# A change to a kernel

A Trainium2 kernel in raw Bass. Each change is traced through the code before it is run; then its result is given, and at the end why.

## The inputs

From the reference program:

~~~python
D_MODEL = 1024
BATCH = 1
SEQ = 512
DEPTH = 1
HEAD_DIM = 64
ROPE_THETA = 10000.0
EPS = 1e-6
ATTN_SCALE = HEAD_DIM ** -0.5
Q_BLOCK = 128
DSA_HEADS = 8
DSA_Q_RANK = 256
DSA_KV_RANK = 128
IDX_HEADS = 8
IDX_DIM = 64
IDX_SCALE = IDX_HEADS ** -0.5 * IDX_DIM ** -0.5
DSA_TOPK_MAX = 256
NSA_HEADS = 8
NSA_KV_HEADS = 2
NSA_GROUP = NSA_HEADS // NSA_KV_HEADS
CMP_BLOCK = 32
CMP_STRIDE = 16
SLC_BLOCK = 64
SLC_COUNT = 16
WINDOW = 512
FORCE_BONUS = 1e4
MIX_WIDTH = DSA_HEADS * HEAD_DIM + NSA_HEADS * HEAD_DIM
IN_SIZES = (DSA_Q_RANK, DSA_KV_RANK, IDX_DIM, IDX_HEADS,
            NSA_HEADS * HEAD_DIM, 3 * 2 * NSA_KV_HEADS * HEAD_DIM, NSA_HEADS * 3)
IN_WIDTH = sum(IN_SIZES)
MEM_LEN = 256
XATTN_HEADS = 4
XATTN_HEAD_DIM = 128
D_FF = 4 * D_MODEL
GRID_W = 64
CTX_LEN = 256
N_ADA = 6
HG_HEADS = 8
HG_DK = 128
HG_DV = 128
HG_CHUNK = 64
CONV_CH = 1024
CONV_K = 31
ATT_HEADS = 8
ATT_KV_HEADS = 4
ATT_GROUP = ATT_HEADS // ATT_KV_HEADS
HEAD_DIM_2 = 128
PEER_HEADS = 8
def setup_inputs(seed=0):
    out = dict(first_inputs(seed))
    for name, value in second_inputs(seed + 1).items():
        if name != "x":
            out[name + "_2"] = value
    return out
def setup_inputs(seed=0):
    import zlib
    import numpy as np
    out = dict(_drawn_inputs(seed))
    spreads = {}
    factors = {'dsa_ckv_g': 4.19,
     'dsa_qn_g': 6.202,
     'dsa_kn_g': 6.979,
     'nsa_qn_g': 6.222,
     'nsa_kn_g': 5.336,
     'norm2_g': 7.792,
     'mem_norm_g': 5.128,
     'xq_norm_g': 7.234,
     'xk_norm_g': 7.205,
     'norm3_g': 4.834,
     'conv_b_2': 60.778,
     'conv_ln_g_2': 19.187,
     'conv_ln_b_2': 19.49,
     'att_qn_g_2': 11.268}
    for name, (base, spread) in spreads.items():
        noise = np.random.default_rng([zlib.crc32(name.encode()), seed]).standard_normal(out[name].shape)
        drawn = base * np.exp(spread * noise) if base else spread * noise
        out[name] = __import__('jax').numpy.asarray(drawn.astype(out[name].dtype))
    for name, factor in factors.items():
        out[name] = (out[name] * factor).astype(out[name].dtype)
    return out
~~~

## The kernel

This version passes the check below. Parts that the changes do not touch are left out, as marked.

~~~python
from contextlib import ExitStack
import itertools
import numpy as np
import concourse.bass as bass
from concourse import mybir
F32 = mybir.dt.float32
U32 = mybir.dt.uint32
U8 = mybir.dt.uint8
ALU = mybir.AluOpType
ACT = mybir.ActivationFunctionType
AX = mybir.AxisListType.X
EPS = 1e-6
# ... lines 13 to 30 left out
class Line:
    def __init__(self, sem):
        self.sem, self.n, self.total, self.named = sem, 0, 1, {}
    def step(self, *name):
        self.n += 1
        if name:
            self.named[name] = self.n
        return self.sem, 1
    def at(self, *name):
        return self.sem, self.named.get(name, 1) if not self.known else self.named[name]
    def end(self):
        return self.sem, self.total
    def own(self, e):
        if self.n:
            e.wait_ge(self.sem, self.n)
# ... lines 46 to 54 left out
    P = property(lambda self: self.line("tensor"))
    A = property(lambda self: self.line("scalar"))
    V = property(lambda self: self.line("vector"))
# ... lines 58 to 65 left out
def drain(g, n):
    for _ in range(n):
        if next(g, 0) == 0:
            return
def build(nc, d, out):
    ctx = ExitStack()
    with ctx:
        def sem(name):
            return ctx.enter_context(nc.semaphore(name))
        NF = 52700
        A = ctx.enter_context(nc.sbuf_tensor("arena", [128, NF], F32))
        LM = ctx.enter_context(nc.sbuf_tensor("lmask", [128, 15 * 128], U8))
        PS = ctx.enter_context(nc.psum_tensor("ps", [128, 8, 512], F32))
        stages = []
        def stage(name):
            stages.append(Stage(name, sem))
            return stages[-1]
        BANKS = tuple(range(8))
        user, turn, where = {}, {}, {}
        def bank(t, which, line, *name):
            k = turn.get(which, 0)
            turn[which] = k + 1
            b = which[k % len(which)]
            if b in user:
                t.wait_ge(*user[b][0].at(*user[b][1]))
            user[b] = (line, name)
            where[line, name] = b
            return b
# ... lines 94 to 101 stand in the diff
                 + [("w_hg", 0), ("w_hg", 1)] + [("w_in2", c) for c in (16, 17, 14, 15)]
                 + [("w_cv", 0), ("w_cv", 1)]
                 + [(n + again, c) for again in ("", "+") for n, m in (("w_at", 2), ("w_o2", 2), ("w_pq", 4)) for c in range(m)])
        slot_sem = [sem(f"s_weights{i}") for i in range(NSLOT)]
        used = {}
        def panel(name, c=0):
            k = ORDER.index((name, c))
            n = 8 * 224 if (name, c) == ("w_in", 3) else 4096
            return A[:, (k % NSLOT) * 4096:(k % NSLOT) * 4096 + n]
        def w3(name, c=0, k=8):
            return panel(name, c).rearrange("p (k n) -> p k n", k=k)
        def loaded(name, c=0):
            k = ORDER.index((name, c))
            n = sum(ORDER[j][0] != "scratch" for j in range(k % NSLOT, k + 1, NSLOT))
            return slot_sem[k % NSLOT], 16 * n
        def done(name, c, line):
            used[name, c] = (line.sem, line.n)
# ... lines 119 to 122 left out
        def take(n):
            o = top[0]
            top[0] += n
            assert top[0] <= NF, top[0]
            return A[:, o:o + n]
# ... lines 128 to 130 left out
        HT = HTf.rearrange("p (k n) -> p k n", k=8)
        CTf = take(2048)
        CT = CTf.rearrange("p (k n) -> p k n", k=8)
# ... lines 134 to 138 left out
        MOD = MODf.rearrange("p (f r) -> p f r", r=2)
# ... lines 140 to 155 left out
        def wait_all(e, *lines):
            for x in lines:
                e.wait_ge(*x.end())
        def turned(t, ps, src):
            return t.transpose(ps, src, ID[0:src.shape[0], 0:src.shape[0]])
        def trans_tensor(t, st, tag, xn, nt, nk=8, flip=0):
# ... lines 162 to 166 left out
        def trans_scalar(a, st, tag, dst, nt, nk=8, flip=0, g=None):
# ... lines 168 to 173 left out
        def trans_vector(v, st, tag, dst, nt, nk=8, flip=0, g=None):
# ... lines 175 to 182 left out
        def mm_tok(t, b, hT, nk, w, n, i):
            for k in range(nk):
                x = t.matmul(PS[:, b, 0:n], hT[:, k, i * 128:(i + 1) * 128], w[:, k, :], start=k == 0, stop=k == nk - 1)
            return x
        def mm_feat(t, b, hT, nk, w, f, n):
            for k in range(nk):
                x = t.matmul(PS[:, b, 0:n], w[:, k, f * 128:(f + 1) * 128], hT[:, k, 0:n], start=k == 0, stop=k == nk - 1)
            return x
# ... lines 191 to 193 left out
        PJ = PJf.rearrange("p (i n) -> p i n", i=4)
# ... lines 195 to 388 left out
        lt = stage("latent")
# ... lines 390 to 481 left out
        cm = stage("compress")
# ... lines 483 to 487 left out
            cm.V.own(v).tensor_scalar(MODf[:, 16:32], MODf[:, 16:32], 1.0, None, ALU.add).then_inc(*cm.V.step("mod"))
# ... lines 489 to 600 left out
        def memory_tensor(t):
            for _ in range(5):
                yield
            t.wait_ge(*me.V.at("xn", 1))
            for k in range(8):
                b = bank(t, (6, 7), me.A, "mt", k)
                for i in range(2):
                    x = turned(t, PS[:, b, 128 * i:128 * i + 128], ME[:, i, 128 * k:128 * k + 128])
                x.then_inc(*me.P.step("mt", k))
                yield
            t.wait_ge(*me.A.at("mt", 7))
            for n in ("w_xk", "w_xv"):
                t.wait_ge(*loaded(n))
                for i in range(2):
                    b = bank(t, (6, 7), me.A, n, i)
                    mm_tok(t, b, MT, 8, w3(n), 512, i).then_inc(*me.P.step(n, i))
                    if i:
                        done(n, 0, me.P)
                    yield
            for _ in range(4):
                yield
            t.wait_ge(*me.V.at("hn", "k"))
            for h in range(4):
                b = bank(t, (6, 7), me.A, "kt", h)
                for i in range(2):
                    x = turned(t, PS[:, b, 128 * i:128 * i + 128], KX[:, i, 128 * h:128 * h + 128])
                x.then_inc(*me.P.step("kt", h))
                done("scratch", 0, me.P)
                yield
        def memory_scalar(a):
            a.wait_ge(s_me, 16)
            a.wait_ge(*before_slot("scratch"))
            for i in range(2):
                me.A.own(a).activation(MSQ, ME[:, i, :], ACT.Square, accum_out=STM[:, i:i + 1]).then_inc(*me.A.step("sq", i))
                yield
            for _ in range(3):
                yield
            for k in range(8):
                a.wait_ge(*me.P.at("mt", k))
                a.activation(MT[:, k, :], PS[:, held(me.A, "mt", k), 0:256], ACT.Copy, scale=pr("nm")[:, k:k + 1]
                             ).then_inc(*me.A.step("mt", k))
                yield
            for n, buf in (("w_xk", KX), ("w_xv", VX)):
                for i in range(2):
                    a.wait_ge(*me.P.at(n, i))
                    a.activation(buf[:, i, :], PS[:, held(me.A, n, i), :], ACT.Copy).then_inc(*me.A.step(n, i))
                    yield
            for _ in range(4):
                yield
            for h in range(4):
                a.wait_ge(*me.P.at("kt", h))
                a.activation(KXT[:, h, :], PS[:, held(me.A, "kt", h), 0:256], ACT.Copy).then_inc(*me.A.step("kt", h))
                yield
        def memory_vector(v):
            yield
            yield
            v.wait_ge(*me.A.at("sq", 1))
            v.tensor_scalar(STM[:, 4:6], STM[:, 0:2], 1.0 / 1024, EPS, ALU.mult, ALU.add).then_inc(*me.V.step("var"))
            yield
            v.wait_ge(*me.G.at("rstd"))
            for i in range(2):
                v.tensor_scalar(ME[:, i, :], ME[:, i, :], STM[:, 4 + i:5 + i], None, ALU.mult).then_inc(*me.V.step("xn", i))
                yield
            for _ in range(12):
                yield
            v.wait_ge(*me.A.at("w_xv", 1))
            yield from head_norm_vector(v, me, "k", KXf, 8, 128, pr("xkn"), MSQ, STM)
            for _ in range(4):
                yield
        def memory_gpsimd(g):
# ... lines 671 to 675 left out
            for _ in range(14):
                yield
# ... lines 678 to 690 stand in the diff
                        w = min(512, u["S"] - c)
                        x = t.matmul(PS[:, b + c // 512, 0:w], u["q"], u["k"][:, c:c + w], start=True, stop=True)
                    x.then_inc(*st.P.step("s", j))
                jj = j - lag
# ... lines 695 to 703 left out
                jj = j - lag - 1
                if 0 <= jj < n:
# ... lines 706 to 708 left out
                    for a, vv in enumerate(u["v"]):
                        y = t.matmul(PS[:, b, 0:vv.shape[-1]], u_turned[st, jj][:, a * 128:a * 128 + 128], vv, start=a == 0,
                                     stop=a == len(u["v"]) - 1)
                    y.then_inc(*st.P.step("pv", jj))
# ... lines 713 to 719 stand in the diff
            for j in range(n + lag + 1):
                jj = j - lag
                if 0 <= jj < n:
# ... lines 723 to 725 left out
                    for c in range(0, nb, 4):
                        w = min(4, nb - c)
                        a.wait_ge(*st.P.at("t", jj, c))
                        a.activation(u_turned[st, jj][:, c * 128:(c + w) * 128], PS[:, held(st.A, "pt", jj, c), 0:w * 128], ACT.Copy
                                     ).then_inc(*st.A.step("pt", jj, c))
                if j < n:
                    u, r, x = units[j], rows[j % 4], u_probs[st, j]
                    a.wait_ge(*st.V.at("max", j))
                    if u["mask"] is not None:
                        a.activation(x, x, ACT.Exp, bias=r[:, 1:2], scale=-1.0, accum_out=r[:, 2:3]).then_inc(*st.A.step("exp", j))
                    else:
                        a.activation(x, scores(j, u, lag), ACT.Exp, bias=r[:, 1:2], accum_out=r[:, 2:3]).then_inc(*st.A.step("exp", j))
# ... lines 738 to 746 left out
        def soft_vector(v, st, units, lag, rows, nsb, hook=None):
            n = len(units)
            for j in range(n + lag + 1):
                if j < n:
# ... lines 751 to 755 left out
                        st.V.own(v).tensor_tensor_reduce(x, scores(j, u, lag), u["mask"], -u["scale"], 3.0e38, ALU.add, ALU.min, r[:, 1:2]
                                                         ).then_inc(*st.V.step("free", j))
                    else:
                        st.V.own(v).tensor_reduce(r[:, 1:2], scores(j, u, lag), AX, ALU.max, negate=True).then_inc(*st.V.step("free", j))
# ... lines 760 to 766 left out
                        st.V.own(v).tensor_tensor(r[:, 3:4], u["part"], r[:, 3:4], ALU.mult).then_inc(*st.V.step())
# ... lines 768 to 840 left out
        def before_vector(v, qt):
# ... lines 842 to 866 left out
            mc = rep(cs("mc")[:, 32 * qt:32 * qt + 32], 4)
# ... lines 868 to 875 left out
            at1.V.own(v).tensor_tensor(s3, s3, bc(SM[:, 0:8], 32), ALU.subtract).then_inc(*at1.V.step("cx", qt))
# ... lines 877 to 916 left out
        for qt in range(4):
            S, qs = (qt + 1) * 128, slice(qt * 128, qt * 128 + 128)
            for h in range(8):
                hs = slice(64 * (h % 2), 64 * (h % 2) + 64)
                units1.append(dict(q=T[hs, h // 2, qs], k=T[hs, 12, :], S=S, mask=MKS[qt % 2][:, 0:S] if qt else causal(0), scale=SCALE,
                                   v=[VD[:, a, :] for a in range(qt + 1)], out=o_dsa(qt, h), by="A", part=None))
                for br, kk, vv in ((1, 14, 1352), (2, 16, 1608)):
                    vo = vv + 64 * (h // 4)
                    units1.append(dict(q=T[hs, 8 + h // 2, qs], k=T[hs, kk + h // 4, :], S=S, mask=causal(qt), scale=SCALE,
# ... lines 926 to 945 stand in the diff
        def attn_scalar(a):
            wait_all(a, lt.V, lt.P, cm.V, cm.P, lp.V)
# ... lines 948 to 964 stand in the diff
        ST2 = A[:, BASE + 4096:BASE + 4160]
        def pn_tensor(t, st, src, nk, ws, dst):
            def turn_tile(i):
                t.wait_ge(*st.V.at("xn", i))
                for k in (0, 4):
                    b = bank(t, BANKS, st.V, "n", i, k)
                    for a in range(4):
                        x = turned(t, PS[:, b, a * 128:(a + 1) * 128], XN2[:, i, (k + a) * 128:(k + a + 1) * 128])
                    x.then_inc(*st.P.step("n", i, k))
            for i in range(4):
                for c, (name, cc, w) in enumerate(ws):
                    b = bank(t, BANKS, st.V, "x", i, c)
                    t.wait_ge(*loaded(name, cc))
                    mm_tok(t, b, src, nk, w, 512, i).then_inc(*st.P.step("x", i, c))
# ... lines 979 to 1012 left out
            pn_tensor(t, ow, OT, 8, [("w_out", c, w3("w_out", c)) for c in range(2)], HT)
# ... lines 1014 to 1026 left out
        def xattn_tensor(t):
# ... lines 1028 to 1034 left out
            t.wait_ge(*loaded("w_xq"))
            for i in range(4):
                b = bank(t, BANKS, xa.A, "q", i)
                mm_tok(t, b, HT, 8, w3("w_xq"), 512, i).then_inc(*xa.P.step("q", i))
# ... lines 1039 to 1048 left out
        def xattn_scalar(a):
# ... lines 1050 to 1053 left out
            for i in range(4):
                a.wait_ge(*xa.P.at("q", i))
                a.activation(QX[:, i, :], PS[:, held(xa.A, "q", i), :], ACT.Copy).then_inc(*xa.A.step("q", i))
# ... lines 1057 to 1061 left out
        def xattn_gpsimd(g):
            for i in range(4):
                drain(head_norm_gpsimd(g, xa, i, 4, ST2), 10)
        def xattn_vector(v):
            for i in range(4):
                v.wait_ge(*xa.A.at("q", i))
                drain(head_norm_vector(v, xa, i, QX[:, i, :], 4, 128, pr("xqn"), SQf[:, 0:512], ST2), 10)
            soft_vector(v, xa, units2, 2, RW2, 4)
            trans_vector(v, xa, "ot", OXT, 4, nk=4)
        xo = stage("xo")
# ... lines 1072 to 1086 stand in the diff
            b = bank(t, (0, 1, 2, 3), ff.A if k % 2 else ff.V, tag, k)
            for i in range(nt):
                x = turned(t, PS[:, b, i * 128:(i + 1) * 128], src[:, i, k * 128:(k + 1) * 128])
            x.then_inc(*ff.P.step(tag, k))
        def modulated_scalar(a, nt, dst, r, tag, k):
            if k % 2:
                a.wait_ge(*ff.P.at(tag, k))
                a.activation(dst[:, k, :], PS[:, held(ff.A, tag, k), 0:128 * nt], ACT.Identity, scale=MOD[:, 8 + k, r:r + 1],
                             bias=MOD[:, k, r:r + 1]).then_inc(*ff.A.step(tag, k))
        def modulated_vector(v, nt, dst, r, tag, k):
            if not k % 2:
                v.wait_ge(*ff.P.at(tag, k))
                v.tensor_scalar(dst[:, k, :], PS[:, held(ff.V, tag, k), 0:128 * nt], MOD[:, 8 + k, r:r + 1], MOD[:, k, r:r + 1], ALU.mult,
                                ALU.add).then_inc(*ff.V.step(tag, k))
        def ffn_tensor(t):
            wait_all(t, xo.V)
            for c in range(8):
                t.wait_ge(*loaded("w_ff_in", c))
                for a in range(4):
                    b = bank(t, BANKS, ff.A, "h", 4 * c + a)
                    mm_feat(t, b, HT, 8, w3("w_ff_in", c), a, 512).then_inc(*ff.P.step("h", 4 * c + a))
                done("w_ff_in", c, ff.P)
            t.wait_ge(*ff.V.at("h", 31))
            for c in range(2):
                for kk in range(4):
                    if c == 1 and kk == 2:
# ... lines 1113 to 1121 stand in the diff
                        if kk == 0:
                            bank(t, (4 * c + i,), ff.V, "y", c, i)
                        for k in range(8):
                            x = t.matmul(PS[:, 4 * c + i, :], AT[:, 8 * kk + k, 128 * i:128 * i + 128], w[:, k, :],
                                         start=kk == 0 and k == 0, stop=kk == 3 and k == 7)
                        x.then_inc(*ff.P.step("y", c, kk, i))
                    done("w_ff_out", 4 * c + kk, ff.P)
            t.wait_ge(*ff.V.at("y", 1, 3))
            for k in range(4, 8):
                modulated_tensor(t, X, 4, "mx", k)
        def ffn_scalar(a):
            for f in range(32):
                a.wait_ge(*ff.P.at("h", f))
# ... lines 1135 to 1142 stand in the diff
            def add_x(c):
                for i in range(4):
# ... lines 1145 to 1148 left out
                v.wait_ge(*ff.A.at("h", f))
                v.tensor_tensor(AT[:, f, :], AT[:, f, :], AT[:, f, :], ALU.mult).then_inc(*ff.V.step("h", f))
# ... lines 1151 to 1158 stand in the diff
        top[0] = BASE
        W0 = top[0]
# ... lines 1161 to 1164 left out
        GD = nc.dram_tensor("aside", (NA, 128, 2048), F32, kind="Internal").ap()
        s_gd = [sem(f"s_gd{j}") for j in range(NA)]
        STG = A[:, NF - 1024:NF]
        asd = stage("aside")
        def aside_tensor(t):
            for j, f in enumerate(ASIDE):
                t.wait_ge(*loaded("w_in2", f))
# ... lines 1172 to 1202 left out
        V = take(2048).rearrange("p (i n) -> p i n", i=4)
        TFo = top[0]
        TF = take(2048)
        KDT = [take(512) for _ in range(2)]
        STt = take(4096).rearrange("p (d h c v) -> p d h c v", d=2, h=4, c=4)
        EL = take(64)
# ... lines 1209 to 1215 stand in the diff
        WL = [take(1024) for _ in range(2)] + QFB
        STx = take(64)
# ... lines 1218 to 1220 left out
        KDc = [TF[:, 1024 * dr:1024 * dr + 1024] for dr in range(2)]
        ELc = [EL[:, 32 + 8 * dr:40 + 8 * dr] for dr in range(2)]
        KDx = [A[:, Z + 2048 * dr:Z + 2048 * dr + 2048] for dr in range(2)]
# ... lines 1224 to 1229 left out
        s_cv = [sem(f"s_cv{k}") for k in range(3)]
        s_tap = [sem(f"s_tap{k}") for k in range(6)]
# ... lines 1232 to 1234 left out
        def taps_scalar(a):
            for k in range(8):
                a.wait_ge(s_tap[k % 6], 32 * (k // 6 + 1))
                a.activation(TAPC[k % 6], TAPC[k % 6], ACT.Sigmoid).then_inc(*tap.A.step("gate", k))
# ... lines 1239 to 1268 left out
        def taps_gpsimd(g):
            for k in range(6):
                taps_fetch(g, k)
            for k in range(5):
                taps_put(g, k)
                if k < 2:
# ... lines 1275 to 1281 stand in the diff
            yield
            st.A.own(a).activation(lf, lf, ACT.Ln, bias=1.0).then_inc(*st.A.step("ln", r))
# ... lines 1284 to 1308 left out
        class Beside:
            def __init__(self, *work):
                self.work = list(work)
            def steps(self, n):
                while n and self.work:
                    if next(self.work[0], 0) == 0:
                        self.work.pop(0)
                    else:
                        n -= 1
# ... lines 1318 to 1321 left out
        def hgrn_tensor(t, gq, fill):
# ... lines 1323 to 1327 left out
            t.wait_ge(*loaded("w_in2", gq))
            for f in range(4):
                b = bank(t, BANKS, st.V, "q", f)
                mm_feat(t, b, HT, 8, w3("w_in2", gq), f, 512).then_inc(*st.P.step("q", f))
            done("w_in2", gq, st.P)
            for dr in range(2):
                c = 2 + 2 * dr + gq
                t.wait_ge(*loaded("w_in2", c))
# ... lines 1336 to 1355 stand in the diff
                    t.wait_ge(*st.V.at("kd", part, dr))
                    for h in range(4):
                        fill(1 if gq == 0 else 0)
                        b = bank(t, (0, 1, 2, 3), st.A, "kt", part, dr, h)
                        for c in range(nc_):
                            x = turned(t, PS[:, b, 128 * c:128 * c + 128], kd[dr][:, n * h + 128 * c:n * h + 128 * c + 128])
# ... lines 1362 to 1369 left out
            for hp in range(2):
# ... lines 1371 to 1396 left out
                for h in range(2):
                    hh = 2 * hp + h
                    b = bank(t, BANKS, st.A, "o", hp, h)
                    for c in range(4):
                        ps = PS[:, b, 128 * c:128 * c + 128]
# ... lines 1402 to 1409 left out
            t.wait_ge(*loaded("w_in2", c))
            for i in range(4):
                b = bank(t, BANKS, st.V, "g", i)
                mm_tok(t, b, HT, 8, w3("w_in2", c), 512, i).then_inc(*st.P.step("g", i))
# ... lines 1414 to 1416 left out
        def hgrn_scalar(a, gq, fill):
# ... lines 1418 to 1422 left out
            beside = Beside(taps_scalar(a)) if gq else Beside()
            for f in range(4):
                a.wait_ge(*st.P.at("q", f))
# ... lines 1426 to 1444 stand in the diff
                a.wait_ge(*tap.V.end())
# ... lines 1446 to 1448 left out
                beside.work += [log_scalar(a, st, r) for r in range(4)]
                beside.steps(ALLSTEPS)
            for part, kd, el in ((0, KDc, ELc), (1, KDx, ELx)):
                for dr in range(2):
                    a.wait_ge(*st.V.at("df", part, dr))
                    a.activation(el[dr], el[dr], ACT.Exp).then_inc(*st.A.step())
                    a.activation(kd[dr], kd[dr], ACT.Exp).then_inc(*st.A.step("kd", part, dr))
# ... lines 1456 to 1463 left out
            for hp in range(2):
# ... lines 1465 to 1471 left out
                for h in range(2):
                    hh = 2 * hp + h
                    a.wait_ge(*st.P.at("o", hp, h))
                    a.activation(O3[:, :, 128 * hh:128 * hh + 128], tiles(PS[:, held(st.A, "o", hp, h), :]), ACT.Copy
                                 ).then_inc(*st.A.step("o", hp, h))
            for i in range(4):
                a.wait_ge(*st.P.at("g", i))
                a.activation(KF[:, 512 * i:512 * i + 512], PS[:, held(st.V, "g", i), :], ACT.Sigmoid).then_inc(*st.A.step("g", i))
# ... lines 1480 to 1482 left out
        def hgrn_gpsimd(g, gq, fill):
# ... lines 1484 to 1489 stand in the diff
                    taps_put(g, k)
# ... lines 1491 to 1494 left out
        def hgrn_vector(v, gq):
# ... lines 1496 to 1500 left out
            beside = Beside(taps_vector(v)) if gq else Beside()
            for f in range(4):
                o = Q[:, 512 * f:512 * f + 512]
                v.wait_ge(*st.A.at("q", f))
# ... lines 1505 to 1517 stand in the diff
                beside.steps(ALLSTEPS)
            def decay(part, dr, B, kd, el):
                edge = 127 if dr == 0 else 0
                st.V.own(v).tensor_copy(el.unsqueeze(2), c3(B)[:, :, edge:edge + 1]).then_inc(*st.V.step())
                st.V.own(v).tensor_tensor(c3(kd), bc(el, 128), c3(B), ALU.subtract).then_inc(*st.V.step("df", part, dr))
            def weigh_keys(part, dr, kd, kk):
                v.wait_ge(*st.A.at("kd", part, dr))
                v.tensor_tensor(kd, kd, kk, ALU.mult).then_inc(*st.V.step("kd", part, dr))
            def states(part, dr, el):
                nc_ = (2, 4)[part]
                order = list(range(nc_)) if dr == 0 else list(range(nc_))[::-1]
                for h in range(4):
                    b = held(st.V, "st", part, dr, h)
                    v.wait_ge(*st.P.at("st", part, dr, h))
                    for n, c in enumerate(order[0:3]):
                        ps, e1 = PS[:, b, 128 * c:128 * c + 128], el[:, nc_ * h + c:nc_ * h + c + 1]
                        if part == 0:
                            o = STt[:, dr, h, (0, 3)[dr], :]
                            if n == 0:
                                v.tensor_copy(o, ps).then_inc(*st.V.step())
# ... lines 1538 to 1612 left out
        MIX = MIXf.rearrange("p (i n) -> p i n", i=4)
# ... lines 1614 to 1619 left out
        QAf, KAf, VAf = [take(n) for n in (4096, 3072, 3072)]
# ... lines 1621 to 1629 left out
        mx = stage("mix")
# ... lines 1631 to 1640 left out
        def merge_tensor(t, st, br, src, hook=None):
# ... lines 1642 to 1647 left out
        def merge_vector(v, st, br, hook=None):
            for c in range(2):
                g3 = GATE[br][c].rearrange("p (i n) -> p i n", i=4)
                v.wait_ge(*st.A.at("gate", br, c))
                for i in range(4):
                    o, ps = MIX[:, i, 512 * c:512 * c + 512], PS[:, held(st.V, "m", br, c, i), :]
# ... lines 1654 to 1661 left out
        def conv_tensor(t):
# ... lines 1663 to 1677 left out
        def conv_scalar(a):
# ... lines 1679 to 1688 left out
            for k in range(8):
                a.wait_ge(*mx.V.at("cn", k))
                a.activation(OX2[:, k, :], CV[:, k, :], ACT.Sigmoid).then_inc(*mx.A.step("cs", k))
# ... lines 1692 to 1721 left out
        def rope2(v, x, nh, i):
# ... lines 1723 to 1730 left out
            v.tensor_tensor(h, x1, cos, ALU.mult).then_inc(*mx.V.step())
            mx.V.own(v)
# ... lines 1733 to 1739 stand in the diff
                yield
            for i in range(4):
# ... lines 1742 to 1756 left out
        def mix_tensor(t):
            wait_all(t, hg[1].V, hg[1].A)
            merge_tensor(t, mx, 0, OX2)
            norm = conv_tensor(t)
# ... lines 1761 to 1770 stand in the diff
                for c in range(2):
                    t.wait_ge(*loaded("w_in2", 14 + c))
# ... lines 1773 to 1778 stand in the diff
            trans_tensor(t, mx, "kt", KA[:, 0:4, :], 4, nk=4)
            trans_tensor(t, mx, "kc", KA[:, 4:6, :], 2, nk=4)
            t.wait_ge(*mx.V.at("rope", 8, 3))
            trans_tensor(t, mx, "qt", QA, 4)
        def mix_scalar(a):
            wait_all(a, hg[1].V, hg[1].P)
            merge_scalar(a, mx, 0)
            norm = conv_scalar(a)
            a.wait_ge(*mx.P.at("m", 0, 1, 3))
            next(norm)
# ... lines 1789 to 1798 stand in the diff
                    a.wait_ge(*mx.P.at("qa", i, c))
                    a.activation(QA[:, i, 512 * c:512 * c + 512], PS[:, held(mx.A, "qa", i, c), :], ACT.Copy
# ... lines 1801 to 1805 left out
            for h in range(1, 8, 2):
                a.wait_ge(*mx.P.at("qt", h))
                a.activation(QT[:, :, h, :], tiles(PS[:, held(mx.A, "qt", h), :]), ACT.Copy, scale=128 ** -0.5).then_inc(*mx.A.step("qt", h))
        def mix_vector(v):
            wait_all(v, hg[1].P, hg[1].A)
            merge_vector(v, mx, 0)
            norm = conv_vector(v)
            next(norm)
            for _ in range(12):
                drain(norm, 1)
            drain(norm, ALLSTEPS)
            made = []
            prep = prepare_vector(v, made)
            for _ in range(8):
                made.append(1)
                drain(prep, 3)
            merge_vector(v, mx, 1, lambda: drain(prep, 4))
            drain(prep, ALLSTEPS)
# ... lines 1824 to 1830 left out
        def mix_gpsimd(g):
            wait_all(g, hg[1].V, hg[1].A, hg[1].P)
# ... lines 1833 to 1838 stand in the diff
            for _ in range(8):
                made.append(1)
                drain(prep, 3)
            g.wait_ge(*mx.V.at("cv", 7))
            merge_gpsimd(g, 1)
            drain(prep, ALLSTEPS)
# ... lines 1845 to 1861 left out
        LROW = [ROW0, GAIN, BIAS, TT0] + [piece(o_ka + 1024 * j) for j in range(3)] + [piece(o_cs)]
# ... lines 1863 to 1874 left out
        s_rows, s_kk = sem("s_rows"), sem("s_kk")
        s_gate = [sem(f"s_gate{j}") for j in range(4)]
        s_xr = [sem("s_xr0"), sem("s_xr1")]
        s_xh = [sem(f"s_xh{j}") for j in range(3)]
# ... lines 1879 to 1893 left out
        def pairs_scalar(a, p, tag, dst):
            for g in range(len(pairs(p))):
                a.wait_ge(*tl.P.at(tag, p, g))
                a.activation(dst[:, 512 * g:512 * g + 512], PS[:, held(tl.A, tag, p, g), :], ACT.Copy).then_inc(*tl.A.step(tag, p, g))
# ... lines 1898 to 1921 left out
            yield from pairs_tensor(t, p, "mx", lambda i: MIX[:, i, :])
# ... lines 1923 to 2016 left out
        def tail_vector(v, p, asked):
            P = PARTS[p]
            if p == 0:
                v.wait_ge(s_rows, 128)
                mod, shift, gain, bias = LROW[1], LROW[2], LROW[3], LROW[7]
# ... lines 2022 to 2025 left out
                tl.V.own(v).tensor_tensor(shift, shift, bias, ALU.add).then_inc(*tl.V.step("bias"))
# ... lines 2027 to 2262 left out
        def in_order(e, part, select, gather=lambda n: None, behind=1):
# ... lines 2264 to 2411 left out
        def tail_program_scalar(a):
# ... lines 2413 to 2415 left out
            drain(work, ALLSTEPS)
        def tail_program_vector(v):
# ... lines 2418 to 2420 left out
            drain(work, ALLSTEPS)
        def tail_program_gpsimd(g):
            rows_load(g)
            drain(rows_gpsimd(g), ALLSTEPS)
        def tensor_program(t):
# ... lines 2426 to 2437 left out
            for gq in range(2):
                part = itertools.islice(aside, 4 * NA)
                hgrn_tensor(t, gq, lambda n: drain(part, n))
            mix_tensor(t)
            tail_program_tensor(t)
        def scalar_program(a):
# ... lines 2444 to 2455 left out
            for gq in range(2):
                part = itertools.islice(aside, 4 * NA)
                hgrn_scalar(a, gq, lambda n: drain(part, n))
            mix_scalar(a)
            tail_program_scalar(a)
        def vector_program(v):
# ... lines 2462 to 2467 left out
            pn_vector(v, ow, pr("n2"), HT)
            xattn_vector(v)
            pn_vector(v, xo, pr("n3"), HT)
# ... lines 2471 to 2475 left out
        def gpsimd_program(g):
# ... lines 2477 to 2484 stand in the diff
            pn_gpsimd(g, xo)
            ffn_gpsimd(g)
            aside = aside_gpsimd(g)
            for gq in range(2):
                part = itertools.islice(aside, 4 * NA)
                hgrn_gpsimd(g, gq, lambda n: drain(part, n))
# ... lines 2491 to 2549 left out
    cm = np.zeros((128, 512), f)
# ... lines 2551 to 2627 left out
~~~

## The check

Each version is built for the chip and then run in the instruction-level simulator with its race detector on. The run must end, and the outputs must be finite and agree with the reference within bounds. A version can fail by a data race, a semaphore race, a deadlock, NaN or inf, wrong values, a read of memory that it has not written, or a refusal by the build. The simulator fills memory that was never written with NaN and refuses most reads of bytes that still belong to an earlier tile.

## Change 1, to the kernel above

~~~diff
--- before.py
+++ after.py
@@ -94,8 +94,9 @@
         def held(line, *name):
             return where.get((line, name), 0)
         NSLOT = 3
+        CTXP = (2, 4, 6, 3, 5, 7, 16, 17)
         ORDER = ([("w_in", c) for c in range(4)] + [("w_ada", c) for c in range(9)] + [("w_cmp", 0), ("w_cmp", 1)]
-                 + [("w_ada", c) for c in range(9, 12)] + [("scratch", 0), ("w_xk", 0), ("w_xv", 0), ("w_out", 0), ("w_out", 1),
+                 + [("w_ada", c) for c in range(9, 12)] + [("w_in2+", c) for c in CTXP] + [("scratch", 0), ("w_xk", 0), ("w_xv", 0), ("w_out", 0), ("w_out", 1),
                                                            ("w_xq", 0), ("w_xo", 0)]
                  + [("w_ff_in", c) for c in range(8)] + [("w_ff_out", c) for c in range(8)]
                  + [("w_in2", c) for c in (0, 2, 4, 6, 12, 13, 10, 11, 18, 8, 1, 3, 5, 7, 19, 20, 21, 22, 23, 9)]
@@ -678,13 +679,80 @@
             yield from head_norm_gpsimd(g, me, "k", 8, STM)
             for _ in range(4):
                 yield
+        CXR = PJ[:, 0:2, 0:1024]
+        CMT = [PJ[:, 2 + k // 4, 256 * (k % 4):256 * (k % 4) + 256] for k in range(8)]
+        CSTG = [PJ[:, j, 0:1024] for j in range(2)]
+        GC = nc.dram_tensor("context", (len(CTXP), 128, 1024), F32, kind="Internal").ap()
+        s_cx, s_gl = sem("s_cx"), sem("s_gl")
+        s_gc = [sem("s_gc0"), sem("s_gc1")]
+        cx = stage("ctx")
+        def context_load(g):
+            g.wait_ge(*lt.A.at("ri", 3))
+            g.dma_start(CXR, d["ctx"].rearrange("a (i p) n -> p (a i) n", p=128)).then_inc(s_cx, 16)
+        def context_tensor(t):
+            t.wait_ge(s_cx, 16)
+            for k in range(8):
+                b = bank(t, (3,), cx.A, "mc", k)
+                for i in range(2):
+                    x = turned(t, PS[:, b, 128 * i:128 * i + 128], CXR[:, i, 128 * k:128 * k + 128])
+                x.then_inc(*cx.P.step("mc", k))
+                yield
+            yield
+            t.wait_ge(*cx.A.at("mc", 7))
+            for j, c in enumerate(CTXP):
+                t.wait_ge(*loaded("w_in2+", c))
+                w = w3("w_in2+", c)
+                by_token = c in (6, 7, 16, 17)
+                for n in range(2 if by_token else 4):
+                    b = bank(t, (3,), cx.A, "p", j, n)
+                    for k in range(8):
+                        if by_token:
+                            x = t.matmul(PS[:, b, :], CMT[k][:, 128 * n:128 * n + 128], w[:, k, :], start=k == 0, stop=k == 7)
+                        else:
+                            x = t.matmul(PS[:, b, 0:256], w[:, k, 128 * n:128 * n + 128], CMT[k], start=k == 0, stop=k == 7)
+                        if k < 7 and k % (2 if by_token else 4) == (1 if by_token else 3):
+                            yield
+                    x.then_inc(*cx.P.step("p", j, n))
+                    done("w_in2+", c, cx.P)
+                    yield
+        def context_scalar(a):
+            a.wait_ge(*lt.A.end())
+            a.wait_ge(*cm.V.at("mod"))
+            for k in range(8):
+                a.wait_ge(*cx.P.at("mc", k))
+                a.activation(CMT[k], PS[:, held(cx.A, "mc", k), 0:256], ACT.Identity, scale=MOD[:, 8 + k, 1:2], bias=MOD[:, k, 1:2]
+                             ).then_inc(*cx.A.step("mc", k))
+                yield
+            yield
+            for j, c in enumerate(CTXP):
+                by_token = c in (6, 7, 16, 17)
+                if j > 1:
+                    a.wait_ge(s_gc[j % 2], 16 * (j // 2))
+                for n in range(2 if by_token else 4):
+                    m = 512 if by_token else 256
+                    for _ in range(m // 128 - 1):
+                        yield
+                    a.wait_ge(*cx.P.at("p", j, n))
+                    a.activation(CSTG[j % 2][:, m * n:m * n + m], PS[:, held(cx.A, "p", j, n), 0:m], ACT.Copy
+                                 ).then_inc(*cx.A.step("p", j, n))
+                    yield
+        def context_gpsimd(g):
+            for j, c in enumerate(CTXP):
+                g.wait_ge(*cx.A.at("p", j, 1 if c in (6, 7, 16, 17) else 3))
+                g.dma_start(GC[j], CSTG[j % 2]).then_inc(s_gc[j % 2], 16)
+        def kept(g, c, dst):
+            for s in s_gc:
+                g.wait_ge(s, 64)
+            g.dma_start(dst, GC[CTXP.index(c)]).then_inc(s_gl, 16)
+        def score_bank(j, u, lag):
+            return 2 * (j % 2) if lag == 1 else j % 4 if u["mask"] is None else j % 3
         def soft_tensor(t, st, units, lag, hook=None):
             n = len(units)
             for j in range(n + lag + 1):
                 if j < n:
                     u = units[j]
                     w = 512 if u["S"] > 512 else u["S"]
-                    b = j % 4 if lag == 2 else 2 * (j % 2)
+                    b = score_bank(j, u, lag)
                     for c in range(0, u["S"], 512):
                         bank(t, (b + c // 512,), st.V if u["mask"] is not None else st.A, "free", j)
                     for c in range(0, u["S"], 512):
@@ -713,7 +781,7 @@
                 if hook:
                     hook(j)
         def scores(j, u, lag):
-            b = j % 4 if lag == 2 else 2 * (j % 2)
+            b = score_bank(j, u, lag)
             return PS[:, b:b + (2 if lag == 1 else 1), :].rearrange("p a n -> p (a n)")[:, 0:u["S"]]
         def soft_scalar(a, st, units, lag, rows, npt, hook=None):
             n = len(units)
@@ -926,20 +994,19 @@
                                        v=[PJ[:, a, vo:vo + 64] for a in range(qt + 1)], out=o_nsa(qt, h), by="V",
                                        part=GT[:, qt, 3 * h + br:3 * h + br + 1]))
         place(at1, units1, SB1, PT1)
-        def attn_hook(coming, memory, after):
+        def attn_hook(coming, beside, after):
             def f(j):
                 n, r = divmod(j, 24)
                 if r == 3 and n:
                     after(n - 1)
-                if j >= 44:
-                    drain(memory, 1)
+                drain(beside, 1)
                 if n < 3:
                     drain(coming[n], 1 + r % 3 // 2 if r < 23 else 100)
             return f
         def attn_tensor(t):
             wait_all(t, lt.A, lp.A, cm.A, cm.V)
             drain(before_tensor(t, 0), 100)
-            memory = memory_tensor(t)
+            memory = itertools.chain(context_tensor(t), memory_tensor(t))
             soft_tensor(t, at1, units1, 2, attn_hook([before_tensor(t, q) for q in (1, 2, 3)], memory, lambda q: after_tensor(t, q)))
             drain(memory, 100)
             after_tensor(t, 3)
@@ -948,17 +1015,19 @@
             for s in s_row:
                 a.wait_ge(s, 64)
             drain(before_scalar(a, 0), 100)
-            memory = memory_scalar(a)
+            memory = itertools.chain(context_scalar(a), memory_scalar(a))
             soft_scalar(a, at1, units1, 2, RW1, 3, attn_hook([before_scalar(a, q) for q in (1, 2, 3)], memory,
                                                              lambda q: after_scalar(a, q)))
             drain(memory, 100)
+            for s in s_gc:
+                a.wait_ge(s, 64)
             after_scalar(a, 3)
         def attn_vector(v):
             wait_all(v, cm.A, cm.P, cm.V)
             for s in s_row:
                 v.wait_ge(s, 64)
             drain(before_vector(v, 0), 100)
-            memory = memory_vector(v)
+            memory = itertools.chain([None] * 73, memory_vector(v))
             soft_vector(v, at1, units1, 2, RW1, 4, attn_hook([before_vector(v, q) for q in (1, 2, 3)], memory, lambda q: None))
             drain(memory, 100)
         XN2 = A[:, BASE:BASE + 4096].rearrange("p (i n) -> p i n", i=4)
@@ -1072,15 +1141,14 @@
         def xo_tensor(t):
             pn_tensor(t, xo, OXT, 4, [("w_xo", 0, w3("w_xo", 0, 4)[:, :, 512 * c:512 * c + 512]) for c in range(2)], HT)
         top[0] = BASE + 4160
-        CX = A[:, NF - 2048:NF].rearrange("p (i n) -> p i n", i=2)
         AT = take(16384).rearrange("p (k n) -> p k n", k=32)
-        s_cx = sem("s_cx")
         ff = stage("ffn")
         XS = nc.dram_tensor("x_spill", (128, 4096), F32, kind="Internal").ap()
         s_spill = sem("s_spill")
         def ffn_gpsimd(g):
             wait_all(g, at1.V, at1.P, at1.A, xo.V)
-            g.dma_start(CX, d["ctx"].rearrange("a (i p) n -> p (a i) n", p=128)).then_inc(s_cx, 16)
+            for c, dst in ((2, BFc), (4, BBc), (6, Vc)):
+                kept(g, c, dst)
             g.wait_ge(*ff.V.at("y", 1, 3))
             g.dma_start(XS, X.rearrange("p i n -> p (i n)")).then_inc(s_spill, 16)
         def modulated_tensor(t, src, nt, tag, k):
@@ -1113,9 +1181,6 @@
                         t.wait_ge(*ff.V.at("y", 0, 3))
                         for k in range(4):
                             modulated_tensor(t, X, 4, "mx", k)
-                        t.wait_ge(s_cx, 16)
-                        for k in range(8):
-                            modulated_tensor(t, CX, 2, "mc", k)
                     t.wait_ge(*loaded("w_ff_out", 4 * c + kk))
                     w = w3("w_ff_out", 4 * c + kk)
                     for i in range(4):
@@ -1135,8 +1200,6 @@
                 a.activation(AT[:, f, :], PS[:, held(ff.A, "h", f), :], ACT.Relu).then_inc(*ff.A.step("h", f))
             for k in range(4):
                 modulated_scalar(a, 4, HT, 0, "mx", k)
-            for k in range(8):
-                modulated_scalar(a, 2, CT, 1, "mc", k)
             for k in range(4, 8):
                 modulated_scalar(a, 4, HT, 0, "mx", k)
         def ffn_vector(v):
@@ -1151,8 +1214,6 @@
             add_x(0)
             for k in range(4):
                 modulated_vector(v, 4, HT, 0, "mx", k)
-            for k in range(8):
-                modulated_vector(v, 2, CT, 1, "mc", k)
             add_x(1)
             for k in range(4, 8):
                 modulated_vector(v, 4, HT, 0, "mx", k)
@@ -1209,7 +1270,8 @@
         Z = top[0]
         assert Z + 5184 <= NF - 1024, (Z + 5184, NF)
         KFc, KBc, BFc, BBc = [take(1024) for _ in range(4)]
-        Vc = take(1024).rearrange("p (i n) -> p i n", i=2)
+        Vc = take(1024)
+        Vc3 = Vc.rearrange("p (i n) -> p i n", i=2)
         top[0] = Z
         PTf = take(1024)
         QFB = [take(1024) for _ in range(2)]
@@ -1275,7 +1337,7 @@
                     taps_fetch(g, 6 + k)
         def log_scalar(a, st, r):
             dr, part, B, lf = LOGS[r]
-            a.wait_ge(*st.A.at("z", dr, 3) if part else st.A.at("zc", dr, 3))
+            a.wait_ge(*st.A.at("z", dr, 3) if part else st.A.at("zc", dr))
             a.activation(lf, B, ACT.Abs).then_inc(*st.A.step())
             yield
             st.A.own(a).activation(lf, lf, ACT.Exp, scale=-1.0).then_inc(*st.A.step())
@@ -1336,20 +1398,18 @@
                 for f in range(4):
                     b = bank(t, BANKS, st.A, "z", dr, f)
                     mm_feat(t, b, HT, 8, w3("w_in2", c), f, 512).then_inc(*st.P.step("z", dr, f))
-                for f in range(4):
-                    b = bank(t, BANKS, st.A, "zc", dr, f)
-                    mm_feat(t, b, CT, 8, w3("w_in2", c), f, 256).then_inc(*st.P.step("zc", dr, f))
                 done("w_in2", c, st.P)
             c = 6 + gq
             t.wait_ge(*loaded("w_in2", c))
-            for i in range(6):
+            for i in range(4):
                 b = bank(t, BANKS, st.A, "v", i)
-                mm_tok(t, b, HT if i < 4 else CT, 8, w3("w_in2", c), 512, i % 4).then_inc(*st.P.step("v", i))
+                mm_tok(t, b, HT, 8, w3("w_in2", c), 512, i).then_inc(*st.P.step("v", i))
             done("w_in2", c, st.P)
             if gq:
                 fill(16)
-            t.wait_ge(*st.A.at("v", 5))
-            for part, kd, v3 in ((0, KDc, Vc), (1, KDx, V)):
+            t.wait_ge(*st.A.at("v", 3))
+            t.wait_ge(s_gl, 48 * (gq + 1))
+            for part, kd, v3 in ((0, KDc, Vc3), (1, KDx, V)):
                 nc_ = (2, 4)[part]
                 n = 128 * nc_
                 for dr in range(2):
@@ -1426,19 +1486,20 @@
                 a.activation(Q[:, 512 * f:512 * f + 512], PS[:, held(st.V, "q", f), :], ACT.Sigmoid).then_inc(*st.A.step("q", f))
                 beside.steps(10 if gq else 2)
             for dr, kk, zz, kkc, zzc in ((0, KF, BF, KFc, BFc), (1, KBk, BB, KBc, BBc)):
-                for tag, n, kk_, zz_ in (("z", 512, kk, zz), ("zc", 256, kkc, zzc)):
-                    for f in range(4):
-                        ps = PS[:, held(st.A, tag, dr, f), 0:n]
-                        a.wait_ge(*st.P.at(tag, dr, f))
-                        a.activation(kk_[:, n * f:n * f + n], ps, ACT.Sigmoid, scale=-1.0).then_inc(*st.A.step())
-                        a.activation(zz_[:, n * f:n * f + n], ps, ACT.Copy).then_inc(*st.A.step(tag, dr, f))
-                        beside.steps((11 if n == 512 else 6) if gq else 2)
+                a.wait_ge(s_gl, 48 * (gq + 1))
+                a.activation(kkc, zzc, ACT.Sigmoid, scale=-1.0).then_inc(*st.A.step("zc", dr))
+                for f in range(4):
+                    ps = PS[:, held(st.A, "z", dr, f), :]
+                    a.wait_ge(*st.P.at("z", dr, f))
+                    a.activation(kk[:, 512 * f:512 * f + 512], ps, ACT.Sigmoid, scale=-1.0).then_inc(*st.A.step())
+                    a.activation(zz[:, 512 * f:512 * f + 512], ps, ACT.Copy).then_inc(*st.A.step("z", dr, f))
+                    beside.steps(17 if gq else 4)
                 if gq == 0:
                     beside.work += [log_scalar(a, st, 2 * dr), log_scalar(a, st, 2 * dr + 1)]
-            for i in range(6):
+            for i in range(4):
                 a.wait_ge(*st.P.at("v", i))
-                a.activation((V if i < 4 else Vc)[:, i % 4, :], PS[:, held(st.A, "v", i), :], ACT.Copy).then_inc(*st.A.step("v", i))
-                beside.steps(10 if gq else 3)
+                a.activation(V[:, i, :], PS[:, held(st.A, "v", i), :], ACT.Copy).then_inc(*st.A.step("v", i))
+                beside.steps(15 if gq else 4)
             beside.steps(ALLSTEPS)
             if gq:
                 fill(16)
@@ -1484,6 +1545,8 @@
             st = hg[gq]
             if gq:
                 wait_all(g, hg[0].V, hg[0].A, hg[0].P)
+                for c, dst in ((3, BFc), (5, BBc), (7, Vc)):
+                    kept(g, c, dst)
                 taps_gpsimd(g)
                 fill(16)
                 for k in range(5, 8):
@@ -1505,13 +1568,12 @@
                 v.tensor_tensor(o, o, PS[:, held(st.V, "q", f), :], ALU.mult).then_inc(*st.V.step("q", f))
                 beside.steps(10 if gq else 2)
             for dr in range(2):
-                for n in (512, 256):
-                    for f in range(4):
-                        beside.steps((11 if n == 512 else 6) if gq else 2)
+                for f in range(4):
+                    beside.steps(17 if gq else 4)
                 if gq == 0:
                     beside.work += [log_vector(v, st, 2 * dr), log_vector(v, st, 2 * dr + 1)]
-            for i in range(6):
-                beside.steps(10 if gq else 3)
+            for i in range(4):
+                beside.steps(15 if gq else 4)
             beside.steps(ALLSTEPS)
             if gq:
                 beside.work += [log_vector(v, st, r) for r in range(4)]
@@ -1733,7 +1795,8 @@
             v.tensor_tensor(x0, e, f, ALU.subtract).then_inc(*mx.V.step())
             v.tensor_tensor(x1, g, h, ALU.add).then_inc(*mx.V.step("rope", nh, i))
         def prepare_vector(v, made):
-            v.wait_ge(*mx.A.at("ka", 5))
+            v.wait_ge(*mx.A.at("ka", 3))
+            v.wait_ge(s_gl, 128)
             yield from head_norm_vector(v, mx, "k", KAf, 24, 128, pr("akn"), TMPf[:, 0:3072], STa)
             for i in range(4):
                 rope2(v, KA[:, i, :], 4, i)
@@ -1761,10 +1824,10 @@
             next(norm)
             for tag, c in (("ka", 16), ("va", 17)):
                 t.wait_ge(*loaded("w_in2", c))
-                for i in range(6):
+                for i in range(4):
                     b = bank(t, BANKS, mx.A, tag, i)
-                    mm_tok(t, b, HT if i < 4 else CT, 8, w3("w_in2", c), 512, i % 4).then_inc(*mx.P.step(tag, i))
-                    drain(norm, 1)
+                    mm_tok(t, b, HT, 8, w3("w_in2", c), 512, i).then_inc(*mx.P.step(tag, i))
+                    drain(norm, 1 + i % 2)
                 done("w_in2", c, mx.P)
             drain(norm, ALLSTEPS)
             for i in range(4):
@@ -1773,6 +1836,7 @@
                     b = bank(t, BANKS, mx.A, "qa", i, c)
                     mm_tok(t, b, HT, 8, w3("w_in2", 14 + c), 512, i).then_inc(*mx.P.step("qa", i, c))
                     done("w_in2", 14 + c, mx.P)
+            t.wait_ge(s_gl, 128)
             t.wait_ge(*mx.V.at("cv", 7))
             merge_tensor(t, mx, 1, CV)
             t.wait_ge(*mx.V.at("rope", 4, 3))
@@ -1789,10 +1853,10 @@
             a.wait_ge(*mx.V.at("m", 0, 1, 3))
             a.wait_ge(s_gd[NA - 1], 32)
             for tag, buf in (("ka", KA), ("va", VA)):
-                for i in range(6):
+                for i in range(4):
                     a.wait_ge(*mx.P.at(tag, i))
                     a.activation(buf[:, i, :], PS[:, held(mx.A, tag, i), :], ACT.Copy).then_inc(*mx.A.step(tag, i))
-                    drain(norm, 1)
+                    drain(norm, 1 + i % 2)
             drain(norm, ALLSTEPS)
             for i in range(4):
                 for c in range(2):
@@ -1833,6 +1897,8 @@
             for k, n in ((0, 16), (1, 16), (2, 96)):
                 g.wait_ge(s_cv[k], n)
             g.dma_start(CVf, CVD).then_inc(s_cvl, 16)
+            kept(g, 16, KAf[:, 2048:3072])
+            kept(g, 17, VAf[:, 2048:3072])
             merge_gpsimd(g, 0)
             made = []
             prep = prepare_gpsimd(g, made)
@@ -2477,8 +2543,10 @@
             norm1_gpsimd(g)
             prep_gpsimd(g)
             latent_gpsimd(g)
+            context_load(g)
             compress_gpsimd(g)
             memory_load(g)
+            context_gpsimd(g)
             drain(memory_gpsimd(g), 100)
             pn_gpsimd(g, ow)
             xattn_gpsimd(g)
~~~

### Trace

1. The hunks, in order:
- ORDER gains eight `w_in2+` panels before `scratch`.
- A `ctx` stage projects the context rows in PJ columns 0:1024, through bank 3, into DRAM `GC`. Semaphores are `s_cx`, `s_gc`, `s_gl`.
- Masked scores move from `j % 4` to `j % 3`.
- The hooks drain context and then memory. The vector gets 73 empty steps. The scalar waits for both `s_gc`.
- FFN drops CX and its modulated `mc` tiles, and issues three `kept` loads.
- `Vc` becomes flat, with `Vc3` as its view.
- HGRN drops the `zc` and `v` 4..5 matmuls, waits for `s_gl`, and its gpsimd issues three loads.
- Mix drops KA/VA tiles 4..5 from matmul and copy. Its gpsimd issues two loads, and vector and tensor wait for 128.
- `context_load` and `context_gpsimd` join the gpsimd program.

2. Slots. The old prefix is 4+9+2+3 = 18, so the new panels have k=18..25 and `scratch` moves from k=18 (slot 0) to k=26 (slot 2). Its predecessor there is k=23, context panel 7. `memory_scalar` waits `before_slot("scratch")`, after `context_scalar` on the same chain. `w_xk` is k=27 in slot 0 behind panel 16, and `w_xv` is k=28 in slot 1 behind panel 17. Every new panel calls `done(..., cx.P)`. `loaded` counts by ORDER and skips scratch. The loader's lines are left out.

3. Do the hooks align?
- Calls 0..7 do `mc` 0..7 on both engines, and call 8 is empty.
- Panel 2: tensor call 9 does k=0..3, and call 10 does k=4..7 and steps `p,0,0`. The scalar yields at call 9 and waits for that step at call 10.
- A by-token chunk takes four calls on each side. Each panel costs eight calls, so the total is 9 + 64 = 73, which matches `[None] * 73`.
- `None == 0` is false, so `drain` continues.
- The loop makes 96 + 3 = 99 calls, and the remainder is drained afterwards. Tensor call k waits only for scalar call k−1 over bank 3, so no cycle forms.

4. Score banks. All `units1` entries carry masks. Unit 0 uses bank 0, unit 3 uses bank 0, unit 95 uses bank 2. `bank` waits for the previous `free` before bank reuse. Context uses bank 3 through the same `user` map, so each transpose or projection waits for the previous copy on `cx.A`. `units2` keeps `j % 4` if unmasked, and any other use is handled by `bank`.

5. Staging. `CSTG[0]` and `CSTG[1]` overlay CXR. The first write follows `cx.P` step `p,0,0`, later than all eight `mc` steps. For j=2 the wait is `s_gc[0] >= 16`, for j=3 `s_gc[1] >= 16`, and for j=7 `s_gc[1] >= 48`. The next DMA of that parity is issued only after the scalar has passed that wait, so fills are not mixed. Four DMAs per parity give 64, as `kept` asks. The scalar waits for 64 before `after_scalar(a, 3)`, which protects later users of PJ.

6. Does overwriting PJ columns 0:1024 destroy live data? Values read in attention begin at 1352. Compression K in input order begins at 968, so 968:1024 depends on whether it has already been moved. The load waits for `lt.A ("ri", 3)`. The consuming lines are left out, so this stays open.

7. Shapes. Panels 2..5 give `[128, 4*256]` by feature, the former `zzc` layout. By-token panels give two 512-wide tiles, the former `Vc` and KA/VA tiles 4..5. ACT reads PSUM and writes fp32 to SBUF, which is legal. DMA touches only SBUF and DRAM.

8. `s_gl`. FFN brings 48, HGRN 1 brings 96, mix brings 128. The second batch follows `wait_all` on HGRN 0, whose scalar and tensor already passed 48. Mix follows HGRN 1 in the same way. All waits are batch totals, so partial completions of concurrent DMAs do not satisfy one early. `zc` now has two names, and `log_scalar` asks for `("zc", dr)`. The vector reads behind scalar steps that follow the DMA wait.

9. FFN destinations. Do they meet AT, which ends at BASE+20544? Q, KF, KBk, BF, BB (10240), V, TF (4096), KDT (1024), STt (4096) and EL (64) put Z near BASE+19520 or later, if the five sit there. BFc is then at BASE+21568 or later, above AT. KFc is lower but is not a DMA target here. `xo.V` closes the previous stages.

10. Mix destinations. Previously scalar wrote KA tiles 4..5 and VA tiles 4..5 after these lines:
`a.wait_ge(*mx.P.at("m", 0, 1, 3))`, `a.wait_ge(*mx.V.at("m", 0, 1, 3))`, `a.wait_ge(s_gd[NA - 1], 32)`.
Nothing in the KA copy consumes those results, so they look like protection of the destination's old contents. STG is `A[:, NF - 1024:NF]`, and GD is 2048 wide against 1024 in STG. Thus 32 fits two store DMAs of the last aside, reading STG. The arena slots QA, KA, VA are taken in sequence, with VA last.

11. What orders the new DMA writes with those users? The gpsimd runs `wait_all(g, hg[1].V, hg[1].A, hg[1].P)`, then the `s_cv` waits, the CVf load, and the two `kept` calls, all before `merge_gpsimd(g, 0)`. `kept` waits only for `s_gc`, reached back in attention. None of the three waits in step 10 stands there. `hg[1]` ends before `mx` merge 0, so it cannot cover that merge. The Trainium skill's DMA page says that the same queue does not order two DMAs: a completion wait is needed. An earlier load into that space is therefore not covered by issue order either.

12. Does the exact overlap follow? The addresses of QAf, KAf and VAf and the gates are left out, so the bytes cannot be added up. The waits could protect only KA tiles 0..3 or QA. Yet `VAf[:, 2048:3072]` is the last piece of the sequence, the one nearest STG.

13. Remaining readers. Vector waits for `ka,3` and 128 before head norm. Tensor waits for 128 before turning `kc` and reading VA. Reads are covered and the old occupants are not visibly covered.

14. Forecast. The context pipeline, counts and banks close. The strongest suspicion is mix: four tiles changed writer from a scalar that waited for merge 0 and `s_gd` to a DMA that waits for neither. The likely first failure is a data race there, with PJ's early overwrite second. Hidden addresses leave room for a pass.

Verdict before the run: it fails with a data race (chance of passing: 42 in 100).

### Result

The version passed the check. It also gave the right result on a Trainium2 chip.

## Why change 1 passed

A near version failed with a data race:

~~~text
RaceCondition: Single-core race (core 0)
WRITE(arena) without proper synchronization with prior op READ(arena) that updates s_gc0 to 64, but this WRITE only waited on s_gc0 >= 48. The prior op is SDMA packets on SWDGE queue 0 (qPoolDynamic) engines 0,1,2,3,4,5,6,7,8,9,10,11,12,13,14,15 (#8 on engine 0).
Prior Instruction I-20672 :  PL DMACopy wait:S[ctx_scalar]>=30 out=[dt.float32@context_set+786432:[[1024, 128], [1, 1024]]] in=[dt.float32@arena_set+25943:[[52700, 128], [1, 1024]]] queue=qPoolDynamic mode=Copy oob_is_err=True cce_op=AluOpType.bypass single_packet=False ant_dge_precooked=False  update:S[s_gc0]+=16
[cut]
~~~

From that version to this one:

~~~diff
--- before.py
+++ after.py
@@ -1020,4 +1020,6 @@
                                                              lambda q: after_scalar(a, q)))
             drain(memory, 100)
+            for s in s_gc:
+                a.wait_ge(s, 64)
             after_scalar(a, 3)
         def attn_vector(v):
~~~

The place most easily broken is the end of the staging area's life. `CSTG[j % 2]` is read by `g.dma_start(GC[j], CSTG[j % 2])`. Inside `context_scalar` the waits are `16 * (j // 2)`, so the last ones, at j=6 and j=7, ask only for 48 on each semaphore. Nothing in that loop waits for the fourth store of either parity.

The near version's message names that store. The offset 786432 is 6 × 128 × 1024, hence `GC[6]`. Its wait for 30 matches the scalar steps through j=6: 8 + 4+4+2+4+4+2+2. It reads `arena` and raises `s_gc0` to 64, while a later arena write had waited only for 48. The writer is cut from the message; likely it is a later reuse of the same PJ bytes, in or after `after_scalar(a, 3)`.

The added `for s in s_gc: a.wait_ge(s, 64)` precedes `after_scalar(a, 3)`, so both fourth stores are complete before the scalar goes on. Later writers on other engines are likely covered through scalar steps. The 64 in `kept` comes only in `ffn_gpsimd`. The deciding rule is in the DMA skill page, and the message applies it: a DMA has finished with its bytes once its full semaphore increment has arrived. Four stores of 16 make 64.

The trace in hindsight. The forecast was wrong. Step 5 reached the real risk and closed it with the right line. The error is in the weighing in step 14. Step 11 is right that none of those three waits stands before the two `kept` calls. Step 10 took `a.wait_ge(s_gd[NA - 1], 32)` and the two merge 0 waits as protection of KA and VA tiles 4..5. Step 12 conceded that they could protect only tiles 0..3 or QA, yet step 14 ranked the race first. No printed line puts an old reader or writer on `KAf[:, 2048:3072]` or `VAf[:, 2048:3072]`, so the step had a missing wait but no pair of accesses. The reading of 32 as two stores from STG was likewise a guess.

The passing run reports no race at mix. What protects those tiles is not settled by the printed lines. Step 6's doubt about PJ columns 968:1024 also produced no fault. The sharper place was the printed loop, whose waits stop at 48 against a total of 64; step 5 had both numbers and named the wait that closes the gap. The counts 73, 99, 48, 96 and 128 hold.

To carry over. When a double-buffered DMA store loop reads staging memory that is reused afterwards, compare the last wait inside the loop with the total increment per semaphore, and look for the wait that covers the final store of each buffer before the reuse.
